# Transformer trunk: differential attention, pooling, sliding-window attention and convolved gated FFNs

A Trainium2 kernel in Tile, and a series of changes to it. Each change is traced through the code, then its result is given.

The kernel keeps the residual stream as eight `x` tiles and runs a mixing layer (`layer_a`), an FFN, a windowed-attention layer (`layer_c`) and a second FFN. The FFN, pooling and output-projection matmuls are three float32r products of a high and a low half, made by `mm3` from tiles that `split` or `norm_feed` wrote on the Scalar engine and on the Vector or GpSimd engine. `weave` interleaves the code of an attention generator with a side generator of projections, so it fixes the order in which tiles of one tag are first written. All large SBUF tiles come from the `acts` pool with a fixed slot count per tag, and matmul outputs come from eight PSUM banks under tags `pss`, `psq` and `psd`. The framework derives the semaphores from reads and writes, and a tile waits for a slot until the last use, read or write, of the slot's earlier owner is done.

## The inputs

The reference program's inputs, by name, type and shape:

~~~text
x: float32 [1, 1024, 1024]
ab_norm: float32 [1, 1024]
ab_w_in: float32 [1, 1024, 2048]
a_q_norm: float32 [1, 64]
a_k_norm: float32 [1, 64]
a_lambda: float32 [1, 4, 64]
a_sub_norm: float32 [1, 128]
b_w_group: float32 [1, 4, 128, 128]
b_scale: float32 [1, 512]
ab_w_out: float32 [1, 1024, 1024]
c_norm: float32 [1, 1024]
c_w_in: float32 [1, 1024, 1280]
c_q_norm: float32 [1, 64]
c_k_norm: float32 [1, 64]
c_sinks: float32 [1, 16]
c_w_out: float32 [1, 1024, 1024]
f_norm: float32 [2, 1024]
f_w_up: float32 [2, 1024, 5632]
f_conv: float32 [2, 3, 5632]
f_conv_b: float32 [2, 5632]
f_w_down: float32 [2, 2816, 1024]
~~~

## The kernel

This version passes the check below.

~~~python
import math
from contextlib import ExitStack
import numpy as np
import concourse.bacc as _bacc
import concourse.bass as bass
import concourse.tile as tile
from concourse import mybir
from concourse.bass_utils import run_bass_kernel_spmd as _run
from concourse._compat import with_exitstack
F32 = mybir.dt.float32
F32R = mybir.dt.float32r
I32 = mybir.dt.int32
AF = mybir.ActivationFunctionType
ALU = mybir.AluOpType
AX = mybir.AxisListType
P = 128
D = 1024
S = 1024
ND = D // P
NB = S // P
HALF = 512
NF = 22
EPS = 1e-6
BIG = 1e30
AH = 4
LAM_INIT = 0.8 - 0.6 * math.exp(-0.3 * 0)
WINDOWS = (2, 4, 8, 16)
NG = 4
PAR_NORM = 0
PAR_AQ, PAR_AK, PAR_SUB, PAR_CQ, PAR_CK = 32, 33, 34, 35, 36
PAR_BS = 37
PAR_SINK = 41
PAR_N = 57
class Trunk:
    def __init__(self, ctx, tc, I, out):
        self.tc, self.nc, self.I, self.out = tc, tc.nc, I, out
        mk = lambda name, bufs, **k: ctx.enter_context(tc.tile_pool(name=name, bufs=bufs, **k))
        self.pc = mk("const", 1)
        self.pa = mk("acts", 1)
        self.pw = mk("weights", 1)
        self.pt = mk("small", 4)
        self.ps = mk("psum", 1, space=bass.MemoryType.PSUM)
        self.pd = mk("spill", 1, space=bass.MemoryType.DRAM)
        self.n = 0
    BUFS = {"x": 8, "xg": 16, "g": 9, "t": 5, "wr": 2, "ws": 8}
    def big(self, tag, dt=F32, shape=(P, 1024)):
        self.n += 1
        return self.pa.tile(list(shape), dt, name=f"{tag}_{self.n}", tag=tag, bufs=self.BUFS[tag])
    def half(self, dt=F32, shape=(P, 512)):
        self.n += 1
        return self.pa.tile(list(shape), dt, name=f"hf_{self.n}", tag="hf", bufs=4)
    def small(self, cols, tag, dt=F32, bufs=2):
        self.n += 1
        return self.pt.tile([P, cols], dt, name=f"{tag}_{self.n}", tag=tag, bufs=bufs)
    BANKS = {"s": 3, "q": 3, "d": 2}
    def bank(self, tag="q"):
        self.n += 1
        return self.ps.tile([P, 512], F32, name=f"ps{tag}_{self.n}", tag="ps" + tag, bufs=self.BANKS[tag])
    def mm3(self, out, pairs):
        k = 0
        n = 3 * len(pairs)
        for (ah, al), (bh, bl) in pairs:
            for a, b in ((ah, bh), (ah, bl), (al, bh)):
                self.nc.tensor.matmul(out, a, b, start=(k == 0), stop=(k == n - 1))
                k += 1
    def urgent(self):
        return self.tc.high_priority(offset=4000)
    def split(self, raw, hi, lo, eng=None):
        nc = self.nc
        nc.scalar.activation(hi, raw, AF.Copy)
        (eng or nc.vector).tensor_tensor(out=lo, in0=raw, in1=hi.bitcast(F32), op=ALU.subtract)
    def weave(self, main, side, rate):
        credit = 0.0
        for cost in main:
            credit += cost * rate
            while credit > 0:
                step = next(side, None)
                if step is None:
                    break
                credit -= step
    @staticmethod
    def drain(gen):
        for _ in gen:
            pass
    def load_split(self, src, tag="ws", shape=(P, 1024)):
        nc = self.nc
        raw = self.big("wr", F32, shape)
        nc.sync.dma_start(raw[:], src)
        hi = self.big(tag, F32R, shape)
        lo = self.big(tag, F32R, shape)
        with self.urgent():
            self.split(raw[:], hi[:], lo[:], nc.gpsimd)
        return hi, lo
    def rsqrt(self, out, z, cols):
        nc = self.nc
        seed = self.small(cols, "seed", I32, bufs=1)
        nc.vector.tensor_scalar(seed[:], z.bitcast(I32), -0.5, float(0x5F3759DF), ALU.mult, ALU.add)
        zh = self.small(cols, "zh", bufs=1)
        nc.vector.tensor_scalar(zh[:], z, -0.5, None, ALU.mult)
        y = seed[:].bitcast(F32)
        for it in range(3):
            t = self.small(cols, "nt", bufs=1)
            nc.vector.tensor_tensor(out=t[:], in0=y, in1=y, op=ALU.mult)
            nc.vector.tensor_tensor(out=t[:], in0=t[:], in1=zh[:], op=ALU.mult)
            if it < 2:
                yn = self.small(cols, "ny")
                dst = yn[:]
            else:
                dst = out
            nc.vector.scalar_tensor_tensor(
                out=dst, in0=t[:], scalar=1.5, in1=y, op0=ALU.add, op1=ALU.mult)
            y = dst
    def setup(self):
        nc, I = self.nc, self.I
        c = lambda name, cols, dt=F32: self.pc.tile([P, cols], dt, name=name, tag=name)
        self.par = c("par", PAR_N)
        nc.sync.dma_start(self.par[:], I["params"])
        self.idn = c("idn", P)
        nc.sync.dma_start(self.idn[:], I["ident"])
        self.cnt = c("cnt", 16)
        nc.sync.dma_start(self.cnt[:], I["counts"])
        nc.vector.reciprocal(self.cnt[:], self.cnt[:])
        self.gq = c("gq", 2)
        nc.vector.tensor_scalar(self.gq[:, 0:1], self.par[:, PAR_AQ:PAR_AQ + 1], -0.125, None, ALU.mult)
        nc.vector.tensor_scalar(self.gq[:, 1:2], self.par[:, PAR_CQ:PAR_CQ + 1], -0.125, None, ALU.mult)
        self.subg = c("subg", 1)
        nc.vector.tensor_scalar(
            self.subg[:], self.par[:, PAR_SUB:PAR_SUB + 1], 1.0 - LAM_INIT, None, ALU.mult)
        self.nsink = c("nsink", 16)
        nc.vector.tensor_scalar(
            self.nsink[:], self.par[:, PAR_SINK:PAR_SINK + 16], -1.0, None, ALU.mult)
        lam = self.half()
        nc.sync.dma_start(lam[:, :256], I["lam"])
        lp = lam[:, :256].rearrange("p (a b d) -> p a b d", a=2, b=2)
        pv = lam[:, 256:384].rearrange("p (a d) -> p a d", a=2)
        nc.vector.tensor_tensor(out=pv, in0=lp[:, :, 0, :], in1=lp[:, :, 1, :], op=ALU.mult)
        ls = c("lamsum", 2)
        nc.vector.tensor_reduce(ls[:], pv, axis=AX.X, op=ALU.add)
        le = c("lamexp", 2)
        nc.scalar.activation(le[:], ls[:], AF.Exp)
        self.neglam = c("neglam", 1)
        nc.vector.scalar_tensor_tensor(
            out=self.neglam[:], in0=le[:, 1:2], scalar=LAM_INIT, in1=le[:, 0:1],
            op0=ALU.subtract, op1=ALU.subtract)
    def norm_begin(self, idx):
        self.nidx = idx
        self.nxg = [(self.big("xg", F32R), self.big("xg", F32R)) for _ in range(ND)]
        self.nacc = [None, None]
        self.nr = self.small(NB, "r", bufs=2)
        self.nrbc = self.big("rbc")
    BUFS["rbc"] = 1
    def norm_feed(self, d, h, x):
        nc = self.nc
        sl = slice(h * HALF, (h + 1) * HALF)
        g = self.par[:, PAR_NORM + 8 * self.nidx + d:PAR_NORM + 8 * self.nidx + d + 1]
        hi, lo = self.nxg[d]
        nc.scalar.activation(hi[:, sl], x, AF.Copy, scale=g)
        nc.vector.scalar_tensor_tensor(
            out=lo[:, sl], in0=x, scalar=g, in1=hi[:, sl].bitcast(F32), op0=ALU.mult, op1=ALU.subtract)
        sq = self.half()
        nc.scalar.activation(sq[:], x, AF.Square)
        if d == 0:
            self.nacc[h] = sq
        else:
            acc = self.nacc[h]
            nc.gpsimd.tensor_tensor(out=acc[:], in0=acc[:], in1=sq[:], op=ALU.add)
    def norm_stats(self, h):
        nc = self.nc
        acc = self.nacc[h]
        pt = self.bank()
        for b in range(4):
            nc.tensor.transpose(pt[:, b * P:(b + 1) * P], acc[:, b * P:(b + 1) * P], self.idn[:])
        ms = self.small(4, "ms")
        nc.vector.tensor_reduce(ms[:], pt[:].rearrange("p (b f) -> p b f", b=4), axis=AX.X, op=ALU.add)
        z = self.small(4, "z")
        nc.vector.tensor_scalar(z[:], ms[:], 1.0 / D, EPS, ALU.mult, ALU.add)
        r = self.nr[:, 4 * h:4 * h + 4]
        self.rsqrt(r, z[:], 4)
        pb = self.bank()
        for b in range(4):
            nc.tensor.matmul(
                pb[:, b * P:(b + 1) * P],
                self.nr[:, 4 * h + b:4 * h + b + 1].to_broadcast([P, P]), self.idn[:],
                start=True, stop=True)
        nc.scalar.activation(self.nrbc[:, h * HALF:(h + 1) * HALF], pb[:], AF.Copy)
    def norm_done(self):
        return self.nxg, self.nr, self.nrbc
    def contract(self, ws, gs, x, after=None):
        nc = self.nc
        order = [(d, h) for d in range(ND) for h in range(2)]
        if after is not None:
            order = [(d, h) for h in range(2) for d in range(ND)]
        for d, h in order:
                yield 0.65 * len(ws)
                po = self.bank("dq"[d % 2])
                self.mm3(po[:], [((wh[:, d * P:(d + 1) * P], wl[:, d * P:(d + 1) * P]), g(h))
                                 for (wh, wl), g in zip(ws, gs)])
                xs = x[d][:, h * HALF:(h + 1) * HALF]
                with self.urgent():
                    nc.vector.tensor_tensor(out=xs, in0=po[:], in1=xs, op=ALU.add)
                if after is not None:
                    after(d, h, xs)
                    if d == ND - 1:
                        after(None, h, None)
    def ffn(self, layer, x, norm, after, begin=lambda: None):
        nc, I = self.nc, self.I
        xg, r, rbc = norm
        self.n += 1
        conv = self.pc.tile([P, 8 * NF], F32, name=f"conv_{self.n}", tag="conv", bufs=1)
        nc.sync.dma_start(conv[:], I["conv"][layer])
        def up_weights(i):
            return [self.load_split(I["w_up"][layer, 2 * i + k]) for k in range(2)]
        def convolve(ps, f):
            cw = lambda k: conv[:, 4 * f + k:4 * f + k + 1]
            hr = self.big("t")
            for h in range(2):
                sl = slice(h * HALF, (h + 1) * HALF)
                nc.vector.tensor_tensor(out=hr[:, sl], in0=ps[h][:], in1=rbc[:, sl], op=ALU.mult)
            c = self.big("t")
            nc.scalar.activation(c[:], hr[:], AF.Identity, bias=cw(3), scale=cw(2))
            nc.vector.scalar_tensor_tensor(
                out=c[:, 1:], in0=hr[:, :S - 1], scalar=cw(1), in1=c[:, 1:], op0=ALU.mult, op1=ALU.add)
            nc.vector.scalar_tensor_tensor(
                out=c[:, 2:], in0=hr[:, :S - 2], scalar=cw(0), in1=c[:, 2:], op0=ALU.mult, op1=ALU.add)
            return c
        def up(i, w):
            pss = [[None, None], [None, None]]
            order = [(0, 0), (1, 0), (0, 1), (1, 1)] if i == 0 else [(0, 0), (0, 1), (1, 0), (1, 1)]
            for k, h in order:
                wh, wl = w[k]
                sl = slice(h * HALF, (h + 1) * HALF)
                pss[k][h] = self.bank("s")
                self.mm3(pss[k][h][:], [((wh[:, d * P:(d + 1) * P], wl[:, d * P:(d + 1) * P]),
                                          (xg[d][0][:, sl], xg[d][1][:, sl])) for d in range(ND)])
            cg = convolve(pss[0], 2 * i)
            th = self.big("t")
            nc.scalar.activation(th[:], cg[:], AF.Tanh, scale=0.5)
            nc.vector.scalar_tensor_tensor(
                out=th[:], in0=th[:], scalar=1.0, in1=cg[:], op0=ALU.add, op1=ALU.mult)
            cu = convolve(pss[1], 2 * i + 1)
            nc.vector.scalar_tensor_tensor(
                out=cu[:], in0=th[:], scalar=0.5, in1=cu[:], op0=ALU.mult, op1=ALU.mult)
            gh, gl = self.big("g", F32R), self.big("g", F32R)
            self.split(cu[:], gh[:], gl[:])
            return gh, gl
        def acc(g):
            gh, gl = g
            return lambda h: (gh[:, h * HALF:(h + 1) * HALF], gl[:, h * HALF:(h + 1) * HALF])
        def down_weights(i):
            return [self.load_split(I["w_down"][layer, i + k]) for k in range(2)]
        steps = [("up", 0), ("up", 1)]
        for i in range(0, NF - 4, 2):
            steps += [("up", i + 2), ("down", i), ("up", i + 3)]
        steps += [("up", NF - 2), ("up", NF - 1), ("down", NF - 4), ("down", NF - 2)]
        load = {"up": up_weights, "down": down_weights}
        gs = {}
        w = load["up"](0)
        for n, (kind, i) in enumerate(steps):
            wn = load[steps[n + 1][0]](steps[n + 1][1]) if n + 1 < len(steps) else None
            if kind == "up":
                gs[i] = up(i, w)
            else:
                last = i == NF - 2
                if last:
                    begin()
                self.drain(self.contract(w, [acc(gs[i]), acc(gs[i + 1])], x, after if last else None))
            w = wn
    def in_weights(self, src):
        return [self.load_split(src[k], shape=(P, 4, 256)) for k in range(2)]
    def in_tokens(self, w, xg, b):
        po = self.bank("d")
        out = po[:, 0:256]
        n = 0
        for d in range(ND):
            wh, wl = w[d // 4]
            xh, xl = (t[:, b * P:(b + 1) * P] for t in xg[d])
            for a, m in ((xh, wh), (xh, wl), (xl, wh)):
                self.nc.tensor.matmul(out, a, m[:, d % 4, :], start=(n == 0), stop=(n == 23))
                n += 1
        return out, po[:, 256:]
    def head_stats(self, po, sq, ms, raw):
        nc = self.nc
        with self.urgent():
            nc.scalar.activation(raw, po, AF.Copy)
            nc.scalar.activation(sq, po, AF.Square)
            nc.vector.tensor_reduce(
                ms, sq.rearrange("p (g e) -> p g e", e=64), axis=AX.X, op=ALU.add)
    def head_norm(self, ms, r, k, raws, blocks):
        nc = self.nc
        cols = NB * k
        msv = ms[:].rearrange("p (b k) -> p b k", k=k)
        rb = r[:, :, None].to_broadcast([P, NB, k])
        z = self.small(cols, "hz", bufs=1)
        zv = z[:].rearrange("p (b k) -> p b k", k=k)
        nc.vector.tensor_tensor(out=zv, in0=msv, in1=rb, op=ALU.mult)
        nc.vector.tensor_tensor(out=zv, in0=zv, in1=rb, op=ALU.mult)
        nc.vector.tensor_scalar(z[:], z[:], 1.0 / 64, EPS, ALU.mult, ALU.add)
        R = self.small(cols, "hr", bufs=1)
        self.rsqrt(R[:], z[:], cols)
        Rv = R[:].rearrange("p (b k) -> p b k", k=k)
        nc.vector.tensor_tensor(out=Rv, in0=Rv, in1=rb, op=ALU.mult)
        for i, raw in enumerate(raws):
            v = raw[:].rearrange("p (b k e) -> p b k e", b=blocks, k=k)
            nc.vector.tensor_tensor(
                out=v, in0=v,
                in1=Rv[:, i * blocks:(i + 1) * blocks, :, None].to_broadcast([P, blocks, k, 64]),
                op=ALU.mult)
    def stack_q(self, get, gain, dsts):
        nc = self.nc
        for h in range(2):
            pt = self.bank()
            for b in range(4):
                nc.tensor.transpose(pt[:, b * P:(b + 1) * P], get(4 * h + b), self.idn[:])
            sl = slice(h * HALF, (h + 1) * HALF)
            for m, dst in enumerate(dsts):
                rows, other = slice(m * 64, (m + 1) * 64), slice((1 - m) * 64, (2 - m) * 64)
                nc.scalar.activation(dst[rows, sl], pt[rows, :], AF.Copy, scale=gain[rows, :])
                nc.vector.scalar_tensor_tensor(
                    out=dst[other, sl], in0=pt[rows, :], scalar=gain[rows, :], in1=dst[rows, sl].bitcast(F32),
                    op0=ALU.mult, op1=ALU.subtract)
    def stack_k(self, get, gain, his, lo):
        nc = self.nc
        for h in range(2):
            pt = self.bank()
            for b in range(4):
                nc.tensor.transpose(pt[:, b * P:(b + 1) * P], get(4 * h + b), self.idn[:])
            sl = slice(h * HALF, (h + 1) * HALF)
            for m, hi in enumerate(his):
                rows, other = slice(m * 64, (m + 1) * 64), slice((1 - m) * 64, (2 - m) * 64)
                nc.scalar.activation(hi[rows, sl], pt[rows, :], AF.Copy, scale=gain[rows, :])
                nc.scalar.activation(hi[other, sl], pt[rows, :], AF.Copy, scale=gain[rows, :])
                nc.vector.scalar_tensor_tensor(
                    out=lo[rows, sl], in0=pt[rows, :], scalar=gain[rows, :], in1=hi[rows, sl].bitcast(F32),
                    op0=ALU.mult, op1=ALU.subtract)
    def scores(self, out, m, q, k, qs, ks):
        nc = self.nc
        his, lo = k
        rows = slice(m * 64, (m + 1) * 64)
        nc.tensor.matmul(out, q[:, qs], his[m][:, ks], start=True, stop=False)
        nc.tensor.matmul(out, q[rows, qs], lo[rows, ks], start=False, stop=True)
    def project_qk(self, w, norm, raws):
        xg, r, _ = norm
        raws += [self.big("x"), self.big("x")]
        ms = self.small(NB * 4, "hms", bufs=2)
        for b in range(NB):
            po, sq = self.in_tokens(w, xg, b)
            self.head_stats(po, sq, ms[:, 4 * b:4 * b + 4],
                            raws[b // 4][:, (b % 4) * 256:(b % 4 + 1) * 256])
            if b == NB - 1:
                self.head_norm(ms, r, 4, raws, 4)
            yield 2.6
    def project_v(self, w, norm, raws):
        xg, r, _ = norm
        raws += [self.big("x"), self.big("x")]
        for b in range(NB):
            po, _ = self.in_tokens(w, xg, b)
            with self.urgent():
                self.nc.scalar.activation(
                    raws[b // 4][:, (b % 4) * 256:(b % 4 + 1) * 256], po, AF.Copy, scale=r[:, b:b + 1])
            yield 2.6
    def split_v(self, raws):
        vs = []
        for i in range(4):
            v = self.big("g", F32R, (P, 2, 2, 2, P))
            src = raws[i // 2][:, (i % 2) * 512:(i % 2 + 1) * 512].rearrange("p (b h e) -> p b h e", b=2, h=2)
            for b in range(2):
                hi, lo = v[:, b, :, 0, :], v[:, b, :, 1, :]
                self.split(src[:, b], hi, lo)
            vs.append(v)
        return vs
    def a_attend(self, h, raws, vs, o):
        nc, I = self.nc, self.I
        tab = self.big("t")
        nc.sync.dma_start(tab[:], I["tab_a"][h])
        q = [self.big("g", F32R) for _ in range(2)]
        k = ([self.big("g", F32R) for _ in range(2)], self.big("g", F32R))
        get = lambda o: (lambda b: raws[b // 4][:, (b % 4) * 256 + o:(b % 4) * 256 + o + P])
        self.stack_q(get(0), self.gq[:, 0:1], q)
        self.stack_k(get(P), self.par[:, PAR_AK:PAR_AK + 1], *k)
        yield 8.0
        ms = self.small(NB, "oms")
        r0 = self.small(NB, "r0")
        for j in range(NB):
            n = (j + 1) * P
            l = self.small(2, "l")
            ps = []
            for m in range(2):
                p = self.big("t")
                low = 3e38
                for c in range(0, n, HALF):
                    w = min(HALF, n - c)
                    e = max(w, 256)
                    s = self.bank("s")
                    self.scores(s[:, :e], m, q[m], k, slice(j * P, (j + 1) * P), slice(c, c + e))
                    mn = self.small(1, "mn")
                    nc.vector.tensor_tensor_reduce(
                        out=p[:, c:c + w], in0=s[:, :w], in1=tab[:, S - n + c:S - n + c + w],
                        scale=1.0, scalar=low, op0=ALU.add, op1=ALU.min, accum_out=mn[:])
                    low = mn[:]
                nc.scalar.activation(p[:, :n], p[:, :n], AF.Exp, bias=mn[:], scale=-1.0,
                                     accum_out=l[:, m:m + 1])
                ps.append(p)
                yield 0.3 + 0.14 * (j + 1)
            rl = self.small(2, "rl")
            nc.vector.reciprocal(rl[:], l[:])
            nc.vector.tensor_copy(r0[:, j:j + 1], rl[:, 0:1])
            al = self.small(1, "al")
            nc.vector.scalar_tensor_tensor(
                out=al[:], in0=l[:, 0:1], scalar=self.neglam[:], in1=rl[:, 1:2],
                op0=ALU.mult, op1=ALU.mult)
            at = ps[0]
            nc.vector.scalar_tensor_tensor(
                out=at[:, :n], in0=ps[1][:, :n], scalar=al[:], in1=at[:, :n], op0=ALU.mult, op1=ALU.add)
            po = self.bank()
            for c in range(0, n, HALF):
                w = min(HALF, n - c)
                pt = self.bank()
                for kb in range(w // P):
                    nc.tensor.transpose(
                        pt[:, kb * P:(kb + 1) * P], at[:, c + kb * P:c + (kb + 1) * P], self.idn[:])
                th, tl = self.half(F32R), self.half(F32R)
                self.split(pt[:, :w], th[:, :w], tl[:, :w])
                for kb in range(w // P):
                    b = c // P + kb
                    v = vs[b // 2][:, b % 2, h % 2].rearrange("p t e -> p (t e)")
                    for t, tt in enumerate((th, tl)):
                        nc.tensor.matmul(po[:, :256], tt[:, kb * P:(kb + 1) * P], v,
                                         start=(b == 0 and t == 0), stop=(b == j and t == 1))
            ob = o[:, j * P:(j + 1) * P]
            nc.vector.tensor_reduce(
                ob, po[:, :256].rearrange("p (t e) -> p e t", t=2), axis=AX.X, op=ALU.add)
            nc.scalar.activation(po[:, 256:384], ob, AF.Square, accum_out=ms[:, j:j + 1])
            yield 0.8 + 0.28 * (j + 1)
        z = self.small(NB, "oz")
        nc.vector.tensor_tensor(out=z[:], in0=ms[:], in1=r0[:], op=ALU.mult)
        nc.vector.tensor_tensor(out=z[:], in0=z[:], in1=r0[:], op=ALU.mult)
        nc.vector.tensor_scalar(z[:], z[:], 1.0 / P, EPS, ALU.mult, ALU.add)
        R = self.small(NB, "oR")
        self.rsqrt(R[:], z[:], NB)
        nc.vector.tensor_tensor(out=R[:], in0=R[:], in1=r0[:], op=ALU.mult)
        ov = o[:].rearrange("p (b e) -> p b e", b=NB)
        nc.vector.tensor_tensor(
            out=ov, in0=ov, in1=R[:, :, None].to_broadcast([P, NB, P]), op=ALU.mult)
        for c in range(2):
            pt = self.bank()
            for b in range(4):
                nc.tensor.transpose(pt[:, b * P:(b + 1) * P], ov[:, 4 * c + b, :], self.idn[:])
            nc.scalar.activation(o[:, c * HALF:(c + 1) * HALF], pt[:], AF.Copy, scale=self.subg[:])
        yield 3.0
    def a_pool(self, g, w, wg, norm, dst):
        nc = self.nc
        xg, _, rbc = norm
        wh, wl = w
        u = self.big("x")
        for h in range(2):
            sl = slice(h * HALF, (h + 1) * HALF)
            pu = self.bank("s")
            self.mm3(pu[:], [((wh[:, d * P:(d + 1) * P], wl[:, d * P:(d + 1) * P]),
                              (xg[d][0][:, sl], xg[d][1][:, sl])) for d in range(ND)])
            nc.vector.tensor_tensor(out=u[:, sl], in0=pu[:], in1=rbc[:, sl], op=ALU.mult)
        win = WINDOWS[g]
        s, step = u, 1
        while step < win:
            t = self.big("t")
            nc.vector.tensor_tensor(out=t[:, step:], in0=s[:, step:], in1=s[:, :S - step], op=ALU.add)
            nc.scalar.activation(t[:, :step], s[:, :step], AF.Copy)
            s, step = t, 2 * step
        nc.vector.tensor_tensor(
            out=s[:, :win - 1], in0=s[:, :win - 1], in1=self.cnt[:, :win - 1], op=ALU.mult)
        nc.vector.scalar_tensor_tensor(
            out=s[:, win - 1:], in0=s[:, win - 1:], scalar=1.0 / win, in1=u[:, win - 1:],
            op0=ALU.mult, op1=ALU.subtract)
        nc.vector.tensor_tensor(
            out=s[:, :win - 1], in0=s[:, :win - 1], in1=u[:, :win - 1], op=ALU.subtract)
        ph, pl = self.big("g", F32R), self.big("g", F32R)
        self.split(s[:], ph[:], pl[:])
        m = self.big("t")
        gh, gl = (t[:, g * P:(g + 1) * P] for t in wg)
        for h in range(2):
            sl = slice(h * HALF, (h + 1) * HALF)
            po = self.bank()
            self.mm3(po[:], [((gh, gl), (ph[:, sl], pl[:, sl]))])
            nc.scalar.activation(m[:, sl], po[:], AF.Copy, scale=self.par[:, PAR_BS + g:PAR_BS + g + 1])
        nc.sync.dma_start(dst, m[:])
    def load_x(self, src):
        x = [self.big("x") for _ in range(ND)]
        for h in range(2):
            for d in range(ND):
                sl = slice(h * HALF, (h + 1) * HALF)
                self.nc.sync.dma_start(x[d][:, sl], src[d * P:(d + 1) * P, sl])
        return x
    def halves(self, t):
        hi, lo = t
        return lambda h: (hi[:, h * HALF:(h + 1) * HALF], lo[:, h * HALF:(h + 1) * HALF])
    def split_mix(self, m, tag):
        hi, lo = self.big(tag, F32R), self.big(tag, F32R)
        self.split(m[:], hi[:], lo[:], self.nc.gpsimd)
        return hi, lo
    def layer_a(self, w, norm, bd, after):
        I = self.I
        nc = self.nc
        raw = self.half()
        nc.sync.dma_start(raw[:], I["w_group"])
        wg = (self.half(F32R), self.half(F32R))
        self.split(raw[:], wg[0][:], wg[1][:])
        for g in range(4):
            wn = self.load_split(I["a_u"][g + 1]) if g < 3 else self.in_weights(I["a_qk"][0])
            self.a_pool(g, w, wg, norm, bd[g * P:(g + 1) * P, :])
            w = wn
        qk = [[] for _ in range(AH)]
        va, vb = [], []
        wv = self.in_weights(I["a_v"][0])
        self.drain(self.project_qk(w, norm, qk[0]))
        w = self.in_weights(I["a_qk"][1])
        self.drain(self.project_v(wv, norm, va))
        def dense():
            wn = self.in_weights(I["a_v"][1])
            yield from self.project_qk(w, norm, qk[1])
            w2 = self.in_weights(I["a_qk"][2])
            yield from self.project_v(wn, norm, vb)
            w3 = self.in_weights(I["a_qk"][3])
            yield from self.project_qk(w2, norm, qk[2])
            yield from self.project_qk(w3, norm, qk[3])
        side = dense()
        mixes = []
        vs = self.split_v(va)
        for h in range(AH - 1):
            mixes.append(self.big("x"))
            if h == 2:
                vs = self.split_v(vb)
            self.weave(self.a_attend(h, qk[h], vs, mixes[h]), side, (0.95, 0.95, 0.8)[h])
        self.drain(side)
        def project_out():
            am = [self.split_mix(mixes[i], "xg") for i in range(2)]
            m2.append(self.split_mix(mixes[2], "xg"))
            x.extend(self.load_x(I["xT"]))
            yield from self.contract([self.load_split(I["a_out"][i]) for i in range(2)],
                                     [self.halves(m) for m in am], x)
            for k in (4, 6):
                ws = [self.load_split(I["a_out"][k + i]) for i in range(2)]
                bm = []
                for i in range(2):
                    raw = self.big("wr")
                    nc.sync.dma_start(raw[:], bd[(k - 4 + i) * P:(k - 3 + i) * P, :])
                    bm.append(self.split_mix(raw, "xg"))
                yield from self.contract(ws, [self.halves(m) for m in bm], x)
        x, m2 = [], []
        side = project_out()
        o3 = self.big("rbc")
        self.weave(self.a_attend(3, qk[3], vs, o3), side, 1.3)
        m3 = self.split_mix(o3, "g")
        ws = [self.load_split(I["a_out"][2 + i]) for i in range(2)]
        self.drain(side)
        self.norm_begin(1)
        self.drain(self.contract(ws, [self.halves(m) for m in (m2[0], m3)], x, after))
        return x
    def c_project_kv(self, w, norm):
        nc = self.nc
        xg, r, _ = norm
        raw = self.big("x")
        ms = self.small(NB * 2, "hms", bufs=2)
        vh, vl = self.big("g", F32R), self.big("g", F32R)
        for b in range(NB):
            po, sq = self.in_tokens(w, xg, b)
            sl = slice(b * P, (b + 1) * P)
            self.head_stats(po[:, :P], sq[:, :P], ms[:, 2 * b:2 * b + 2], raw[:, sl])
            nc.scalar.activation(vh[:, sl], po[:, P:], AF.Copy, scale=r[:, b:b + 1])
            nc.vector.scalar_tensor_tensor(
                out=vl[:, sl], in0=po[:, P:], scalar=r[:, b:b + 1], in1=vh[:, sl].bitcast(F32),
                op0=ALU.mult, op1=ALU.subtract)
        self.head_norm(ms, r, 2, [raw], NB)
        k = ([self.big("g", F32R) for _ in range(2)], self.big("g", F32R))
        self.stack_k(lambda b: raw[:, b * P:(b + 1) * P], self.par[:, PAR_CK:PAR_CK + 1], *k)
        return k, (vh, vl)
    def c_attend(self, g, raws, k, v, o):
        nc, I = self.nc, self.I
        tab = self.big("t")
        nc.sync.dma_start(tab[:], I["tab_c"][g])
        tabv = tab[:].rearrange("p (i c) -> p i c", i=4)
        q = [self.big("g", F32R) for _ in range(4)]
        for t in range(2):
            get = lambda b: raws[b // 4][:, (b % 4) * 256 + t * P:(b % 4) * 256 + (t + 1) * P]
            self.stack_q(get, self.gq[:, 1:2], (q[t], q[2 + t]))
        yield 5.0
        for j in range(NB):
            p = self.big("t")
            sv = [self.bank("s") for _ in range(2)]
            pv = p[:].rearrange("p (i c) -> p i c", i=4)
            c0 = 0 if j == 0 else (j - 1) * P
            w = P if j == 0 else 2 * P
            mn = self.small(4, "cmn")
            l = self.small(4, "cl")
            for i in range(4):
                self.scores(sv[i // 2][:, (i % 2) * 256:(i % 2 + 1) * 256], i // 2, q[i], k,
                            slice(j * P, (j + 1) * P), slice(c0, c0 + 256))
                nc.vector.tensor_tensor_reduce(
                    out=pv[:, i, :w], in0=sv[i // 2][:, (i % 2) * 256:(i % 2) * 256 + w], in1=tabv[:, i, 256 - w:], scale=1.0,
                    scalar=self.nsink[:, 4 * g + i:4 * g + i + 1], op0=ALU.add, op1=ALU.min,
                    accum_out=mn[:, i:i + 1])
                nc.scalar.activation(pv[:, i, :w], pv[:, i, :w], AF.Exp, bias=mn[:, i:i + 1],
                                     scale=-1.0, accum_out=l[:, i:i + 1])
            es = self.small(4, "es")
            nc.vector.tensor_tensor(
                out=es[:], in0=mn[:], in1=self.par[:, PAR_SINK + 4 * g:PAR_SINK + 4 * g + 4], op=ALU.add)
            nc.scalar.activation(es[:], es[:], AF.Exp)
            nc.vector.tensor_tensor(out=l[:], in0=l[:], in1=es[:], op=ALU.add)
            rl = self.small(4, "crl")
            nc.vector.reciprocal(rl[:], l[:])
            nc.vector.tensor_tensor(
                out=pv[:, :, :w], in0=pv[:, :, :w],
                in1=rl[:, :, None].to_broadcast([P, 4, w]), op=ALU.mult)
            po = self.bank()
            nk = w // P
            for kv in range(2):
                pt = self.bank()
                for kb in range(nk):
                    for t in range(2):
                        nc.tensor.transpose(
                            pt[:, (2 * kb + t) * P:(2 * kb + t + 1) * P],
                            pv[:, 2 * kv + t, kb * P:(kb + 1) * P], self.idn[:])
                th, tl = self.half(F32R), self.half(F32R)
                self.split(pt[:, :2 * w], th[:, :2 * w], tl[:, :2 * w])
                sl = lambda kb: slice((c0 // P + kb) * P, (c0 // P + kb + 1) * P)
                ts = lambda kb: slice(kb * 256, (kb + 1) * 256)
                self.mm3(po[:, kv * 256:(kv + 1) * 256],
                         [((v[0][:, sl(kb)], v[1][:, sl(kb)]), (th[:, ts(kb)], tl[:, ts(kb)]))
                          for kb in range(nk)])
            oc = slice((j % 4) * P, (j % 4 + 1) * P)
            for kv in range(2):
                rows = slice(64 * kv, 64 * kv + 64)
                nc.scalar.activation(
                    o[j // 4][rows, :, oc],
                    po[rows, kv * 256:(kv + 1) * 256].rearrange("p (t q) -> p t q", t=2), AF.Copy)
            yield 4.0
    def layer_c(self, norm, xd, after):
        I = self.I
        k, v = self.c_project_kv(self.in_weights(I["c_kv"]), norm)
        qs = [[] for _ in range(NG)]
        w0 = self.in_weights(I["c_q"][0])
        self.drain(self.project_qk(w0, norm, qs[0]))
        def dense():
            for g in range(1, NG):
                yield from self.project_qk(self.in_weights(I["c_q"][g]), norm, qs[g])
        shape = (P, 2, HALF)
        def split_o(o, tag):
            hs = []
            for h in range(2):
                hi, lo = self.big(tag, F32R, shape), self.big(tag, F32R, shape)
                self.split(o[h][:], hi[:], lo[:], self.nc.gpsimd)
                hs.append((hi, lo))
            return [(lambda h, t=t: (hs[h][0][:, t, :], hs[h][1][:, t, :])) for t in range(2)]
        side = dense()
        os = []
        for g in range(NG - 1):
            os.append([self.big("x", F32, shape) for _ in range(2)])
            self.weave(self.c_attend(g, qs[g], k, v, os[g]), side, 0.6)
        self.drain(side)
        x, sp = [], []
        def project_out():
            sp.extend(split_o(os[g], "xg") for g in range(NG - 1))
            x.extend(self.load_x(xd))
            for g in range(NG - 1):
                ws = [self.load_split(I["c_out"][2 * g + t]) for t in range(2)]
                yield from self.contract(ws, sp[g], x)
        side = project_out()
        o3 = [self.big("rbc", F32, shape), self.big("t", F32, shape)]
        self.weave(self.c_attend(3, qs[3], k, v, o3), side, 1.5)
        g3 = split_o(o3, "g")
        ws = [self.load_split(I["c_out"][6 + t]) for t in range(2)]
        self.drain(side)
        self.norm_begin(3)
        self.drain(self.contract(ws, g3, x, after))
        return x
    def feed(self, spill=None):
        def after(d, h, xs):
            if d is None:
                self.norm_stats(h)
            else:
                self.norm_feed(d, h, xs)
                if spill is not None:
                    self.nc.sync.dma_start(spill[d * P:(d + 1) * P, h * HALF:(h + 1) * HALF], xs)
        return after
    def run(self):
        w = self.load_split(self.I["a_u"][0])
        self.setup()
        xd = self.pd.tile([D, S], F32, name="xd", tag="xd")
        x = self.load_x(self.I["xT"])
        self.norm_begin(0)
        f = self.feed()
        for h in range(2):
            for d in range(ND):
                f(d, h, x[d][:, h * HALF:(h + 1) * HALF])
            f(None, h, None)
        bd = self.pd.tile([512, S], F32, name="bd", tag="bd")
        x = self.layer_a(w, self.norm_done(), bd, self.feed())
        norm = self.norm_done()
        self.ffn(0, x, norm, self.feed(xd), lambda: self.norm_begin(2))
        x = self.layer_c(self.norm_done(), xd, self.feed())
        norm = self.norm_done()
        def store(d, h, xs):
            if d is not None:
                self.nc.sync.dma_start(
                    self.out[d * P:(d + 1) * P, h * HALF:(h + 1) * HALF], xs)
        self.ffn(1, x, norm, store)
@with_exitstack
def trunk_kernel(ctx: ExitStack, tc: tile.TileContext, I, out):
    Trunk(ctx, tc, I, out).run()
def _constants():
    p = np.arange(P, dtype=np.float64)[:, None]
    tab_a = np.zeros((AH, P, S), np.float32)
    rel = p + (S - P) - np.arange(S)[None, :]
    for h in range(AH):
        slope = 2.0 ** (-8.0 * (h + 1) / AH)
        tab_a[h] = np.where(rel >= 0, slope * rel, BIG)
    rel = P + p - np.arange(2 * P)[None, :]
    valid = (rel >= 0) & (rel < P)
    tab_c = np.zeros((NG, P, 4, 2 * P), np.float32)
    for g in range(NG):
        for i in range(4):
            hd = 8 * (i // 2) + 2 * g + i % 2
            slope = np.float32(2.0 ** (-8.0 * (hd + 1) / 16))
            tab_c[g, :, i] = np.where(valid, slope * rel.astype(np.float32), np.float32(BIG))
    counts = np.tile(np.arange(1, 17, dtype=np.float32)[None], (P, 1))
    return tab_a, tab_c.reshape(NG, P, 1024), counts, np.eye(P, dtype=np.float32)
def kernel(x, ab_norm, ab_w_in, a_q_norm, a_k_norm, a_lambda, a_sub_norm, b_w_group, b_scale,
           ab_w_out, c_norm, c_w_in, c_q_norm, c_k_norm, c_sinks, c_w_out,
           f_norm, f_w_up, f_conv, f_conv_b, f_w_down):
    A = lambda a: np.asarray(a)
    C = np.ascontiguousarray
    x, ab_w_in, c_w_in = A(x), A(ab_w_in), A(c_w_in)
    f_w_up, f_w_down, f_conv, f_conv_b = A(f_w_up), A(f_w_down), A(f_conv), A(f_conv_b)
    cols = lambda v: A(v).reshape(-1, P).T
    twice = lambda v: np.concatenate([A(v).reshape(64, 1)] * 2, axis=0)
    heads = [8 * (i // 2) + 2 * g + i % 2 for g in range(NG) for i in range(4)]
    row = lambda v: np.broadcast_to(A(v).reshape(1, -1), (P, A(v).size))
    params = np.concatenate([
        cols(ab_norm), cols(A(f_norm)[0]), cols(c_norm), cols(A(f_norm)[1]),
        twice(a_q_norm), twice(a_k_norm), cols(a_sub_norm), twice(c_q_norm), twice(c_k_norm),
        cols(b_scale), row(A(c_sinks)[0][heads])], axis=1)
    def chunks(w, n):
        return w.reshape(ND, P, -1, n).transpose(2, 1, 0, 3)
    wa = ab_w_in[0]
    qk = np.concatenate([wa[:, :512].reshape(D, 4, 1, P), wa[:, 512:1024].reshape(D, 4, 1, P)], axis=2)
    a_qk = chunks(qk.reshape(D, 1024), 256).reshape(4, P, 2, 1024).transpose(0, 2, 1, 3)
    a_v = chunks(wa[:, 1024:1536], 256).reshape(2, P, 2, 1024).transpose(0, 2, 1, 3)
    a_u = chunks(wa[:, 1536:], P).reshape(4, P, 1024)
    wc = c_w_in[0]
    order = [hd for g in range(NG) for hd in (2 * g, 8 + 2 * g, 2 * g + 1, 9 + 2 * g)]
    cq = wc[:, :1024].reshape(D, 16, 64)[:, order].reshape(D, 1024)
    c_q = chunks(cq, 256).reshape(4, P, 2, 1024).transpose(0, 2, 1, 3)
    c_kv = chunks(wc[:, 1024:], 256).reshape(P, 2, 1024).transpose(1, 0, 2)
    c_out = A(c_w_out)[0].reshape(16, 64, D)[order].reshape(ND, P, D)
    w_up = np.stack([
        chunks(np.stack([f_w_up[l][:, :NF * P].reshape(D, NF, P),
                         f_w_up[l][:, NF * P:].reshape(D, NF, P)], axis=2).reshape(D, 2 * NF * P), P)
        .reshape(2 * NF, P, 1024) for l in range(2)])
    cw = np.concatenate([f_conv, f_conv_b[:, None, :]], axis=1)
    conv = cw.reshape(2, 4, 2, NF, P).transpose(0, 4, 3, 2, 1).reshape(2, P, NF * 2 * 4)
    tab_a, tab_c, counts, ident = _constants()
    ins = {
        "xT": x[0].T, "params": params, "lam": row(a_lambda), "ident": ident, "counts": counts,
        "tab_a": tab_a, "tab_c": tab_c, "conv": conv,
        "a_qk": a_qk, "a_v": a_v, "a_u": a_u,
        "w_group": A(b_w_group)[0].transpose(1, 0, 2).reshape(P, 512),
        "a_out": A(ab_w_out)[0].reshape(ND, P, D),
        "c_q": c_q, "c_kv": c_kv, "c_out": c_out,
        "w_up": w_up, "w_down": f_w_down.reshape(2, NF, P, D),
    }
    ins = {k: C(v) for k, v in ins.items()}
    nc = _bacc.Bacc("TRN2", target_bir_lowering=False, num_devices=1)
    aps, arrays = {}, []
    for i, (k, v) in enumerate(ins.items()):
        aps[k] = nc.dram_tensor(f"in_{i}_dram", v.shape, mybir.dt.from_np(v.dtype), kind="ExternalInput").ap()
    out = nc.dram_tensor("out_0_dram", (D, S), F32, kind="ExternalOutput").ap()
    with tile.TileContext(nc, schedule_with_timeline_sim=True) as tc:
        trunk_kernel(tc, aps, out)
    nc.finalize()
    r = _run(nc, [{f"in_{i}_dram": v for i, v in enumerate(ins.values())}], core_ids=[0])
    return C(r.results[0]["out_0_dram"].T)[None]
~~~

## The check

Each version is built for the chip and then run in the instruction-level simulator with its race detector on. The run must end, and the outputs must be finite and agree with the reference within bounds. A version can fail by a data race (a PSUM bank conflict among them), a semaphore race, a deadlock, NaN or inf, wrong values, a read of memory that it has not written, or a refusal by the build. The simulator fills memory that was never written with NaN and refuses most reads of bytes that still belong to an earlier tile. Tile gives a tile its slot at its first write; tiles of one tag take their slots in the order in which the code first writes them, while other ready work may be reordered; a deadlock over slots is found when the kernel is built.

## Change 1, to the kernel above

~~~diff
--- before.py
+++ after.py
@@ -202,7 +202,7 @@
                     after(d, h, xs)
                     if d == ND - 1:
                         after(None, h, None)
-    def ffn(self, layer, x, norm, after, begin=lambda: None):
+    def ffn(self, layer, x, norm, after):
         nc, I = self.nc, self.I
         xg, r, rbc = norm
         self.n += 1
@@ -246,25 +246,24 @@
         def acc(g):
             gh, gl = g
             return lambda h: (gh[:, h * HALF:(h + 1) * HALF], gl[:, h * HALF:(h + 1) * HALF])
-        def down_weights(i):
-            return [self.load_split(I["w_down"][layer, i + k]) for k in range(2)]
-        steps = [("up", 0), ("up", 1)]
-        for i in range(0, NF - 4, 2):
-            steps += [("up", i + 2), ("down", i), ("up", i + 3)]
-        steps += [("up", NF - 2), ("up", NF - 1), ("down", NF - 4), ("down", NF - 2)]
-        load = {"up": up_weights, "down": down_weights}
-        gs = {}
-        w = load["up"](0)
-        for n, (kind, i) in enumerate(steps):
-            wn = load[steps[n + 1][0]](steps[n + 1][1]) if n + 1 < len(steps) else None
-            if kind == "up":
-                gs[i] = up(i, w)
-            else:
-                last = i == NF - 2
-                if last:
-                    begin()
-                self.drain(self.contract(w, [acc(gs[i]), acc(gs[i + 1])], x, after if last else None))
+        w = up_weights(0)
+        pend = None
+        gs = []
+        for i in range(NF):
+            wn = up_weights(i + 1) if i + 1 < NF else None
+            gs.append(up(i, w))
             w = wn
+            if pend is not None and i % 2 == 0:
+                self.down(layer, pend, acc, x, None)
+                pend = None
+            if len(gs) == 2:
+                pend = (i - 1, gs)
+                gs = []
+        self.down(layer, pend, acc, x, after)
+    def down(self, layer, pend, acc, x, after):
+        i0, gs = pend
+        ws = [self.load_split(self.I["w_down"][layer, i0 + k], tag="g") for k in range(len(gs))]
+        self.drain(self.contract(ws, [acc(g) for g in gs], x, after))
     def in_weights(self, src):
         return [self.load_split(src[k], shape=(P, 4, 256)) for k in range(2)]
     def in_tokens(self, w, xg, b):
@@ -694,7 +693,7 @@
         bd = self.pd.tile([512, S], F32, name="bd", tag="bd")
         x = self.layer_a(w, self.norm_done(), bd, self.feed())
         norm = self.norm_done()
-        self.ffn(0, x, norm, self.feed(xd), lambda: self.norm_begin(2))
+        self.ffn_last(0, x, norm, 2, self.feed(xd))
         x = self.layer_c(self.norm_done(), xd, self.feed())
         norm = self.norm_done()
         def store(d, h, xs):
@@ -702,6 +701,14 @@
                 self.nc.sync.dma_start(
                     self.out[d * P:(d + 1) * P, h * HALF:(h + 1) * HALF], xs)
         self.ffn(1, x, norm, store)
+    def ffn_last(self, layer, x, norm, idx, after):
+        started = []
+        def wrapped(d, h, xs):
+            if not started:
+                started.append(1)
+                self.norm_begin(idx)
+            after(d, h, xs)
+        self.ffn(layer, x, norm, wrapped)
 @with_exitstack
 def trunk_kernel(ctx: ExitStack, tc: tile.TileContext, I, out):
     Trunk(ctx, tc, I, out).run()
~~~

This change replaces `ffn`'s prefetched step list with a loop that calls a new `down`, loads the down weights under tag `g`, and starts `norm_begin(2)` from `ffn_last`'s wrapper. Two things are to be checked: whether the nine `g` slots cover the pending pair, the newer `up` output and `down`'s weights together, and whether `norm_begin(2)` runs before the first `norm_feed` of that norm.

`BUFS` gives tag `g` nine slots. Each `up` writes two `g` tiles, `gh` and `gl`, that live until their pair's `contract` has read them. At `i == 2` the outputs of `up(0)` and `up(1)` hold four slots and `up(2)` holds two. `down` then calls `load_split` twice with `tag="g"`, for four more. The first weight's `hi` and `lo` and the second's `hi` fill nine. The second `lo`, written by the subtract in `split`, is a tenth tile.

Each `contract` step accumulates six matmuls in `mm3`, and the sixth reads that `lo`. The two steps of `d == 0` therefore keep both `psd` banks, `d == 2` never starts, and the pending four tiles are never fully read. `up(2)`'s pair is read only by the following `down`. The tenth tile waits for slots whose readers wait for it.

`wrapped` calls `norm_begin(idx)` once, under `started`, ahead of `after(d, h, xs)`, and only the last `down` receives it. That order holds, but the schedule stops at the `g` slots first.

Verdict: it deadlocks.

Result: the version deadlocked.

~~~text
DeadlockException: Deadlock detected!
Tile conv_2532_13809 (needed by I-13810, InstDMACopy from kernel.py::210) is waiting for a slot of tag 'conv' of pool 'const' (bufs=1); all of that tag's slots are held by conv_1063_4909.
Tile psd_1131_5369 (needed by I-5370, InstMatmult from kernel.py::64) is waiting for a slot of tag 'psd' of pool 'psum' (bufs=2); all of that tag's slots are held by psd_1127_5337, psd_1128_5345.
Tile psq_1134_5393 (needed by I-5394, InstMatmult from kernel.py::64) is waiting for a slot of tag 'psq' of pool 'psum' (bufs=3); all of that tag's slots are held by psq_1129_5353, psq_1130_5361, psq_1133_5385.
[cut]
~~~

## Change 2, to the kernel above

~~~diff
--- before.py
+++ after.py
@@ -99,7 +99,7 @@
         nc.vector.tensor_scalar(zh[:], z, -0.5, None, ALU.mult)
         y = seed[:].bitcast(F32)
         for it in range(3):
-            t = self.small(cols, "nt", bufs=1)
+            t = self.small(cols, "nt")
             nc.vector.tensor_tensor(out=t[:], in0=y, in1=y, op=ALU.mult)
             nc.vector.tensor_tensor(out=t[:], in0=t[:], in1=zh[:], op=ALU.mult)
             if it < 2:
@@ -142,6 +142,11 @@
         nc.vector.scalar_tensor_tensor(
             out=self.neglam[:], in0=le[:, 1:2], scalar=LAM_INIT, in1=le[:, 0:1],
             op0=ALU.subtract, op1=ALU.subtract)
+        self.conv = []
+        for l in range(2):
+            t = c(f"conv{l}", 2 * NF * 4)
+            nc.sync.dma_start(t[:], I["conv"][l])
+            self.conv.append(t)
     def norm_begin(self, idx):
         self.nidx = idx
         self.nxg = [(self.big("xg", F32R), self.big("xg", F32R)) for _ in range(ND)]
~~~

This change gives `rsqrt`'s `nt` tile two buffers and loads two `conv{l}` tiles into the constant pool during `setup`. Two things are to be checked: whether the `const`, `small`, `acts` and other SBUF tiles together still fit a partition, and whether each iteration of `rsqrt` still reads the `t` it has just written as `nt` alternates slots.

`mk` makes `const` and `acts` before `small`. `acts` has 49 slots of 4096 bytes per partition and four `hf` slots of 2048, which is 204 KiB. With tiles padded to 32 bytes, `const` took 1760 bytes, 704 of them for the `conv` tile that `ffn` still allocates. `conv0` and `conv1` add 704 each, giving 3168. The Trainium skill's SBUF page leaves about 208 KiB of a partition after the DMA scratch, so at most 928 bytes remain for `small`.

In `small`, `head_norm`'s 32 columns make `seed`, `zh`, `nt`, `ny`, `hz`, `hr` and `hms` 128 bytes wide. With `nt` doubled they need ten slots, 1280 bytes. Fifteen narrower tags take two 32-byte slots each, 960 bytes. The sum, 2240, does not fit in 928.

In `rsqrt` each iteration binds its own `t`, writes it with `y` times `y`, scales it by `zh` and reads it in `scalar_tensor_tensor`. The third iteration takes the first's slot only after that read. The values hold, but the pool cannot be placed.

Verdict: the build refuses it.

Result: the version was refused by the build.

~~~text
ValueError: Not enough space for pool "small" with 2.1875 kb per partition, max_allocated=0 in MemoryType.SB. There was 0.75 kb per partition left
  Pool allocated at kernel.py:37
  line 781, in kernel: trunk_kernel(tc, aps, out)
~~~

## Change 3, to the kernel above

~~~diff
--- before.py
+++ after.py
@@ -694,7 +694,7 @@
         bd = self.pd.tile([512, S], F32, name="bd", tag="bd")
         x = self.layer_a(w, self.norm_done(), bd, self.feed())
         norm = self.norm_done()
-        self.ffn(0, x, norm, self.feed(xd), lambda: self.norm_begin(2))
+        self.ffn_last(0, x, norm, 2, self.feed(xd))
         x = self.layer_c(self.norm_done(), xd, self.feed())
         norm = self.norm_done()
         def store(d, h, xs):
@@ -702,6 +702,14 @@
                 self.nc.sync.dma_start(
                     self.out[d * P:(d + 1) * P, h * HALF:(h + 1) * HALF], xs)
         self.ffn(1, x, norm, store)
+    def ffn_last(self, layer, x, norm, idx, after):
+        started = []
+        def wrapped(d, h, xs):
+            if not started:
+                started.append(1)
+                self.norm_begin(idx)
+            after(d, h, xs)
+        self.ffn(layer, x, norm, wrapped)
 @with_exitstack
 def trunk_kernel(ctx: ExitStack, tc: tile.TileContext, I, out):
     Trunk(ctx, tc, I, out).run()
~~~

This change routes the first `ffn` call through a new `ffn_last`, whose wrapper calls `norm_begin(2)` at the first `after` callback instead of through `begin`. Two things are to be checked: whether `nidx`, `nxg`, `nacc`, `nr` and `nrbc` are replaced once and before the first `norm_feed`, and whether the old `xg` and `rbc` tiles have had their last reads before the new ones take their slots.

In `ffn`, `last` is true only for `("down", NF - 2)`, so only that `contract` receives `wrapped`; `begin` keeps its empty default. The first callback is `after(0, 0, xs)`. `started` is empty there, so `norm_begin(2)` sets `nidx`, `nxg`, `nacc`, `nr` and `nrbc`, and only then does `after(d, h, xs)` reach `norm_feed`. All later callbacks, including the two with `d` equal to `None`, find `started` filled. The fields are replaced once, before their first use.

`norm_begin` calls `tile()` and emits no instruction, so its 16 `xg` tiles and one `rbc` tile take slots at their first writes, in `norm_feed` and `norm_stats`. `ffn` unpacked `xg, r, rbc = norm` earlier and keeps the old tiles. Their readers in `ffn` are the matmuls of `up` and the multiplies by `rbc` in `convolve`. `steps` ends with `up` 20, `up` 21, `down` 18, `down` 20, so every such read stands before the last `contract` and none needs anything it writes. The 16 `xg` slots and the single `rbc` slot come free, and the new tiles follow.

Verdict: it passes the check.

Result: the version passed the check.

## Change 4, to the kernel above

~~~diff
--- before.py
+++ after.py
@@ -93,9 +93,9 @@
         return hi, lo
     def rsqrt(self, out, z, cols):
         nc = self.nc
-        seed = self.small(cols, "seed", I32, bufs=1)
+        seed = self.small(cols, "seed", I32)
         nc.vector.tensor_scalar(seed[:], z.bitcast(I32), -0.5, float(0x5F3759DF), ALU.mult, ALU.add)
-        zh = self.small(cols, "zh", bufs=1)
+        zh = self.small(cols, "zh")
         nc.vector.tensor_scalar(zh[:], z, -0.5, None, ALU.mult)
         y = seed[:].bitcast(F32)
         for it in range(3):
~~~

This change lets the `seed` and `zh` tiles in `rsqrt` use the default two buffers instead of one. Two things are to be checked: whether the enlarged `small` pool fits in a partition beside `acts` and `const`, and whether `seed` and `zh` keep their values until the last iteration of their own `rsqrt` call has read them.

`head_norm` calls `rsqrt` with up to 32 columns, so `seed` and `zh` are 128 bytes per partition. At that width `small` now holds `seed` 2, `zh` 2, `nt` 1, `ny` 2, `hz` 1, `hr` 1 and `hms` 2: eleven slots, 1408 bytes. Fifteen narrower tags have two slots, each padded to 32 bytes, for 960. The pool needs 2368 bytes.

Ahead of it, `acts` takes 49 slots of 4096 bytes and four `hf` slots of 2048, which is 204 KiB. `const` takes 1760 bytes: `par` 256, `idn` 512, `conv` 704, `cnt` and `nsink` 64 each, and five tiles padded to 32. The Trainium skill's SBUF page gives about 208 KiB usable per partition on trn2. Subtracting both leaves at most 2336 bytes, 32 short of what `small` asks for.

The values themselves are safe. `seed` is read as `y` in iteration 0 and `zh` in all three iterations; a later call reusing either slot waits for those reads. The layout is what fails, and the build refuses the `small` pool.

Verdict: the build refuses it.

Result: the version was refused by the build.

~~~text
ValueError: Not enough space for pool "small" with 2.3125 kb per partition, max_allocated=0 in MemoryType.SB. There was 2.125 kb per partition left
  Pool allocated at kernel.py:37
  line 776, in kernel: trunk_kernel(tc, aps, out)
~~~

## Change 5, to the kernel above

~~~diff
--- before.py
+++ after.py
@@ -26,6 +26,8 @@
 LAM_INIT = 0.8 - 0.6 * math.exp(-0.3 * 0)
 WINDOWS = (2, 4, 8, 16)
 NG = 4
+RATES_A = (0.95, 0.95, 0.95, 1.2)
+RATES_C = (0.65, 0.65, 0.65, 1.2)
 PAR_NORM = 0
 PAR_AQ, PAR_AK, PAR_SUB, PAR_CQ, PAR_CK = 32, 33, 34, 35, 36
 PAR_BS = 37
@@ -63,8 +65,8 @@
             for a, b in ((ah, bh), (ah, bl), (al, bh)):
                 self.nc.tensor.matmul(out, a, b, start=(k == 0), stop=(k == n - 1))
                 k += 1
-    def urgent(self):
-        return self.tc.high_priority(offset=4000)
+    def urgent(self, offset=4000):
+        return self.tc.high_priority(offset=offset)
     def split(self, raw, hi, lo, eng=None):
         nc = self.nc
         nc.scalar.activation(hi, raw, AF.Copy)
@@ -521,38 +523,40 @@
             w3 = self.in_weights(I["a_qk"][3])
             yield from self.project_qk(w2, norm, qk[2])
             yield from self.project_qk(w3, norm, qk[3])
-        side = dense()
+        x, am = [], {}
+        def project_out():
+            for i in range(2):
+                am[i] = self.split_mix(mixes[i], "xg")
+            x.extend(self.load_x(I["xT"]))
+            for k in (4, 6, 0):
+                ws = [self.load_split(I["a_out"][k + i]) for i in range(2)]
+                ms = []
+                for i in range(2):
+                    if k == 0:
+                        ms.append(am[i])
+                        continue
+                    raw = self.big("wr")
+                    nc.sync.dma_start(raw[:], bd[(k - 4 + i) * P:(k - 3 + i) * P, :])
+                    ms.append(self.split_mix(raw, "xg"))
+                yield from self.contract(ws, [self.halves(m) for m in ms], x)
+        def chain(*gens):
+            for gen in gens:
+                yield from gen()
+        side = chain(dense, project_out)
         mixes = []
         vs = self.split_v(va)
-        for h in range(AH - 1):
-            mixes.append(self.big("x"))
+        for h in range(AH):
+            mixes.append(self.big("x" if h < AH - 1 else "rbc"))
             if h == 2:
                 vs = self.split_v(vb)
-            self.weave(self.a_attend(h, qk[h], vs, mixes[h]), side, (0.95, 0.95, 0.8)[h])
-        self.drain(side)
-        def project_out():
-            am = [self.split_mix(mixes[i], "xg") for i in range(2)]
-            m2.append(self.split_mix(mixes[2], "xg"))
-            x.extend(self.load_x(I["xT"]))
-            yield from self.contract([self.load_split(I["a_out"][i]) for i in range(2)],
-                                     [self.halves(m) for m in am], x)
-            for k in (4, 6):
-                ws = [self.load_split(I["a_out"][k + i]) for i in range(2)]
-                bm = []
-                for i in range(2):
-                    raw = self.big("wr")
-                    nc.sync.dma_start(raw[:], bd[(k - 4 + i) * P:(k - 3 + i) * P, :])
-                    bm.append(self.split_mix(raw, "xg"))
-                yield from self.contract(ws, [self.halves(m) for m in bm], x)
-        x, m2 = [], []
-        side = project_out()
-        o3 = self.big("rbc")
-        self.weave(self.a_attend(3, qk[3], vs, o3), side, 1.3)
-        m3 = self.split_mix(o3, "g")
+            self.weave(self.a_attend(h, qk[h], vs, mixes[h]), side, RATES_A[h])
+            if h == 2:
+                am[2] = self.split_mix(mixes[2], "xg")
+        am[3] = self.split_mix(mixes[3], "g")
         ws = [self.load_split(I["a_out"][2 + i]) for i in range(2)]
         self.drain(side)
         self.norm_begin(1)
-        self.drain(self.contract(ws, [self.halves(m) for m in (m2[0], m3)], x, after))
+        self.drain(self.contract(ws, [self.halves(am[i]) for i in (2, 3)], x, after))
         return x
     def c_project_kv(self, w, norm):
         nc = self.nc
@@ -649,23 +653,25 @@
                 self.split(o[h][:], hi[:], lo[:], self.nc.gpsimd)
                 hs.append((hi, lo))
             return [(lambda h, t=t: (hs[h][0][:, t, :], hs[h][1][:, t, :])) for t in range(2)]
-        side = dense()
-        os = []
-        for g in range(NG - 1):
-            os.append([self.big("x", F32, shape) for _ in range(2)])
-            self.weave(self.c_attend(g, qs[g], k, v, os[g]), side, 0.6)
-        self.drain(side)
-        x, sp = [], []
+        x, os, sp = [], [], []
         def project_out():
-            sp.extend(split_o(os[g], "xg") for g in range(NG - 1))
+            for g in range(NG - 2):
+                sp.append(split_o(os[g], "xg"))
             x.extend(self.load_x(xd))
             for g in range(NG - 1):
                 ws = [self.load_split(I["c_out"][2 * g + t]) for t in range(2)]
                 yield from self.contract(ws, sp[g], x)
-        side = project_out()
-        o3 = [self.big("rbc", F32, shape), self.big("t", F32, shape)]
-        self.weave(self.c_attend(3, qs[3], k, v, o3), side, 1.5)
-        g3 = split_o(o3, "g")
+        def chain(*gens):
+            for gen in gens:
+                yield from gen()
+        side = chain(dense, project_out)
+        for g in range(NG):
+            last = g == NG - 1
+            os.append([self.big("rbc" if last else "x", F32, shape), self.big("t" if last else "x", F32, shape)])
+            self.weave(self.c_attend(g, qs[g], k, v, os[g]), side, RATES_C[g])
+            if g == NG - 2:
+                sp.append(split_o(os[g], "xg"))
+        g3 = split_o(os[NG - 1], "g")
         ws = [self.load_split(I["c_out"][6 + t]) for t in range(2)]
         self.drain(side)
         self.norm_begin(3)
@@ -673,10 +679,12 @@
         return x
     def feed(self, spill=None):
         def after(d, h, xs):
-            if d is None:
-                self.norm_stats(h)
-            else:
-                self.norm_feed(d, h, xs)
+            with self.urgent(8000):
+                if d is None:
+                    self.norm_stats(h)
+                else:
+                    self.norm_feed(d, h, xs)
+            if d is not None:
                 if spill is not None:
                     self.nc.sync.dma_start(spill[d * P:(d + 1) * P, h * HALF:(h + 1) * HALF], xs)
         return after
~~~

This change chains `dense` and `project_out` into one side stream woven through every head in `layer_a` and `layer_c`, and raises the priority of `feed`'s norm work. Two things are to be checked: whether `load_x`'s eight `x` tiles can get slots without a cycle with `mixes[2]` and `qk[3]`, and whether `os[2]` and `qs[3]` can likewise coexist with `load_x(xd)` in `layer_c`.

`a_attend` yields 42.36 in total, so at 0.95 a head earns 40.24 credit and `weave` takes 16 `dense` steps of 2.6. Heads 0 and 1 use all 32. `project_out` therefore starts at head 2's first yield, ahead of `j = 0`, and `load_x` writes eight `x` tiles before `mixes[2]` is first written by the `tensor_reduce` into `ob`.

`x` has eight slots. `qk[3]` keeps two until head 3's `stack_q` and `stack_k`, so six tiles load and the seventh waits. `mixes[2]` stands behind it, so head 2's `po` banks for `j` 0, 1 and 2 cannot be reduced and hold all three `psq` banks. Head 3's transposes of `qk[3]` need a `psq` bank. Thus the seventh tile waits on `qk[3]`, that on `psq`, that on `mixes[2]`, and that on the seventh tile.

`layer_c` has a second fault. `dense`'s 24 steps end at head 2's `j = 1`, and `load_x(xd)` comes at `j = 2`, before `os[2][1]` is written at `j = 4`: nine tiles for eight slots. Its input passes through `layer_a`, which stops first.

Verdict: it deadlocks.

Result: the version deadlocked.

~~~text
DeadlockException: Deadlock detected!
Tile conv_2532_13809 (needed by I-13810, InstDMACopy from kernel.py::212) is waiting for a slot of tag 'conv' of pool 'const' (bufs=1); all of that tag's slots are held by conv_1063_4909.
Tile x_600_3211 (needed by I-3219, InstDMACopy from kernel.py::492) is waiting for a slot of tag 'x' of pool 'acts' (bufs=8); all of that tag's slots are held by x_484_2644, x_485_2645, x_594_3205, x_595_3206, x_596_3207, x_597_3208, x_598_3209, x_599_3210.
Tile wr_985_4607 (needed by I-4608, InstDMACopy from kernel.py::90) is waiting for a slot of tag 'wr' of pool 'acts' (bufs=2); all of that tag's slots are held by wr_816_4024, wr_819_4030.
[cut]
~~~

## Change 6, to the kernel above

~~~diff
--- before.py
+++ after.py
@@ -1,5 +1,6 @@
 import math
 from contextlib import ExitStack
+from itertools import islice
 import numpy as np
 import concourse.bacc as _bacc
 import concourse.bass as bass
@@ -26,6 +27,8 @@
 LAM_INIT = 0.8 - 0.6 * math.exp(-0.3 * 0)
 WINDOWS = (2, 4, 8, 16)
 NG = 4
+RATES_A = (0.95, 0.95, 0.95, 1.2)
+RATES_C = (0.65, 0.65, 0.65, 1.2)
 PAR_NORM = 0
 PAR_AQ, PAR_AK, PAR_SUB, PAR_CQ, PAR_CK = 32, 33, 34, 35, 36
 PAR_BS = 37
@@ -63,8 +66,8 @@
             for a, b in ((ah, bh), (ah, bl), (al, bh)):
                 self.nc.tensor.matmul(out, a, b, start=(k == 0), stop=(k == n - 1))
                 k += 1
-    def urgent(self):
-        return self.tc.high_priority(offset=4000)
+    def urgent(self, offset=4000):
+        return self.tc.high_priority(offset=offset)
     def split(self, raw, hi, lo, eng=None):
         nc = self.nc
         nc.scalar.activation(hi, raw, AF.Copy)
@@ -521,38 +524,40 @@
             w3 = self.in_weights(I["a_qk"][3])
             yield from self.project_qk(w2, norm, qk[2])
             yield from self.project_qk(w3, norm, qk[3])
-        side = dense()
+        x, am = [], {}
+        def project_out():
+            for i in range(2):
+                am[i] = self.split_mix(mixes[i], "xg")
+            x.extend(self.load_x(I["xT"]))
+            for k in (4, 6, 0):
+                ws = [self.load_split(I["a_out"][k + i]) for i in range(2)]
+                ms = []
+                for i in range(2):
+                    if k == 0:
+                        ms.append(am[i])
+                        continue
+                    raw = self.big("wr")
+                    nc.sync.dma_start(raw[:], bd[(k - 4 + i) * P:(k - 3 + i) * P, :])
+                    ms.append(self.split_mix(raw, "xg"))
+                yield from self.contract(ws, [self.halves(m) for m in ms], x)
+        def chain(*gens):
+            for gen in gens:
+                yield from gen()
+        side = chain(dense, project_out)
         mixes = []
         vs = self.split_v(va)
-        for h in range(AH - 1):
-            mixes.append(self.big("x"))
+        for h in range(AH):
+            mixes.append(self.big("x" if h < AH - 1 else "rbc"))
             if h == 2:
                 vs = self.split_v(vb)
-            self.weave(self.a_attend(h, qk[h], vs, mixes[h]), side, (0.95, 0.95, 0.8)[h])
-        self.drain(side)
-        def project_out():
-            am = [self.split_mix(mixes[i], "xg") for i in range(2)]
-            m2.append(self.split_mix(mixes[2], "xg"))
-            x.extend(self.load_x(I["xT"]))
-            yield from self.contract([self.load_split(I["a_out"][i]) for i in range(2)],
-                                     [self.halves(m) for m in am], x)
-            for k in (4, 6):
-                ws = [self.load_split(I["a_out"][k + i]) for i in range(2)]
-                bm = []
-                for i in range(2):
-                    raw = self.big("wr")
-                    nc.sync.dma_start(raw[:], bd[(k - 4 + i) * P:(k - 3 + i) * P, :])
-                    bm.append(self.split_mix(raw, "xg"))
-                yield from self.contract(ws, [self.halves(m) for m in bm], x)
-        x, m2 = [], []
-        side = project_out()
-        o3 = self.big("rbc")
-        self.weave(self.a_attend(3, qk[3], vs, o3), side, 1.3)
-        m3 = self.split_mix(o3, "g")
+            self.weave(self.a_attend(h, qk[h], vs, mixes[h]), side, RATES_A[h])
+            if h == 2:
+                am[2] = self.split_mix(mixes[2], "xg")
+        am[3] = self.split_mix(mixes[3], "g")
         ws = [self.load_split(I["a_out"][2 + i]) for i in range(2)]
         self.drain(side)
         self.norm_begin(1)
-        self.drain(self.contract(ws, [self.halves(m) for m in (m2[0], m3)], x, after))
+        self.drain(self.contract(ws, [self.halves(am[i]) for i in (2, 3)], x, after))
         return x
     def c_project_kv(self, w, norm):
         nc = self.nc
@@ -649,23 +654,25 @@
                 self.split(o[h][:], hi[:], lo[:], self.nc.gpsimd)
                 hs.append((hi, lo))
             return [(lambda h, t=t: (hs[h][0][:, t, :], hs[h][1][:, t, :])) for t in range(2)]
-        side = dense()
-        os = []
-        for g in range(NG - 1):
-            os.append([self.big("x", F32, shape) for _ in range(2)])
-            self.weave(self.c_attend(g, qs[g], k, v, os[g]), side, 0.6)
-        self.drain(side)
-        x, sp = [], []
+        x, os, sp = [], [], []
         def project_out():
-            sp.extend(split_o(os[g], "xg") for g in range(NG - 1))
+            for g in range(NG - 2):
+                sp.append(split_o(os[g], "xg"))
             x.extend(self.load_x(xd))
             for g in range(NG - 1):
                 ws = [self.load_split(I["c_out"][2 * g + t]) for t in range(2)]
                 yield from self.contract(ws, sp[g], x)
-        side = project_out()
-        o3 = [self.big("rbc", F32, shape), self.big("t", F32, shape)]
-        self.weave(self.c_attend(3, qs[3], k, v, o3), side, 1.5)
-        g3 = split_o(o3, "g")
+        def chain(*gens):
+            for gen in gens:
+                yield from gen()
+        side = chain(dense, project_out)
+        for g in range(NG):
+            last = g == NG - 1
+            os.append([self.big("rbc" if last else "x", F32, shape), self.big("t" if last else "x", F32, shape)])
+            self.weave(self.c_attend(g, qs[g], k, v, os[g]), side, RATES_C[g])
+            if g == NG - 2:
+                sp.append(split_o(os[g], "xg"))
+        g3 = split_o(os[NG - 1], "g")
         ws = [self.load_split(I["c_out"][6 + t]) for t in range(2)]
         self.drain(side)
         self.norm_begin(3)
@@ -673,10 +680,12 @@
         return x
     def feed(self, spill=None):
         def after(d, h, xs):
-            if d is None:
-                self.norm_stats(h)
-            else:
-                self.norm_feed(d, h, xs)
+            with self.urgent(8000):
+                if d is None:
+                    self.norm_stats(h)
+                else:
+                    self.norm_feed(d, h, xs)
+            if d is not None:
                 if spill is not None:
                     self.nc.sync.dma_start(spill[d * P:(d + 1) * P, h * HALF:(h + 1) * HALF], xs)
         return after
~~~

This change imports `islice`, runs `dense` then `project_out` as one chained side stream across all heads of both layers, and wraps `feed`'s norm calls in `urgent(8000)`. Two things are to be checked: whether `sp[2]` is appended before `project_out` in `layer_c` indexes it, and whether every `x` slot awaited by `load_x` or `mixes[2]` is released by work that does not depend on it.

In `layer_c`, `project_out` appends `sp[0]` and `sp[1]`, and the loop appends `sp[2]` after head 2's `weave`. A head yields 37, or 24.05 credit at 0.65. Heads 0 and 1 take ten `dense` steps each; head 2 takes the last four and 11 of the 16 steps of the first `contract`. `sp[2]` is indexed two contracts in, so it exists by then.

In `layer_a`, a head's 42.36 at 0.95 buys 16 steps, so `dense`'s 32 are spent after head 1. Head 2's first yield enters `project_out`, and `load_x` writes eight `x` tiles before `mixes[2]` gets its first write at `j = 0`. `qk[3]` owns two of eight slots until head 3 transposes it, so the seventh load waits and `mixes[2]` queues behind.

Without `mixes[2]`, `po` of `j` 0, 1 and 2 fills the three `psq` slots. Head 3's transposes need one, so `qk[3]` is never freed, and the seventh load never starts. Nor could eight residual tiles, live past the contract that reads `am[2]`, share eight slots with `mixes[2]`. The schedule deadlocks.

Verdict: it deadlocks.

Result: the version deadlocked.

~~~text
DeadlockException: Deadlock detected!
Tile conv_2532_13809 (needed by I-13810, InstDMACopy from kernel.py::213) is waiting for a slot of tag 'conv' of pool 'const' (bufs=1); all of that tag's slots are held by conv_1063_4909.
Tile x_600_3211 (needed by I-3219, InstDMACopy from kernel.py::493) is waiting for a slot of tag 'x' of pool 'acts' (bufs=8); all of that tag's slots are held by x_484_2644, x_485_2645, x_594_3205, x_595_3206, x_596_3207, x_597_3208, x_598_3209, x_599_3210.
Tile wr_985_4607 (needed by I-4608, InstDMACopy from kernel.py::91) is waiting for a slot of tag 'wr' of pool 'acts' (bufs=2); all of that tag's slots are held by wr_816_4024, wr_819_4030.
[cut]
~~~
